# A change to a kernel

A Trainium2 kernel in raw Bass. Each change is traced through the code before it is run; then its result is given, and at the end why.

## The inputs

From the reference program:

~~~python
D_MODEL = 1024
BATCH = 1
SEQ = 256
DEPTH = 1
GRID_W = 64
CTX_LEN = 256
RET_HEADS = 8
RET_QK_DIM = 128
RET_V_DIM = 256
RET_QK = RET_HEADS * RET_QK_DIM
RET_V = RET_HEADS * RET_V_DIM
RET_CHUNK = 128
ROPE_BASE = 10000.0
CONV_DIM = D_MODEL
CONV_WIDTH = 31
N_BRANCHES = 2
N_GROUPS = 4
EXPERTS_PER_GROUP = 8
N_EXPERTS = N_GROUPS * EXPERTS_PER_GROUP
EXPERT_TOP_K = 2
EXPERT_FF = 512
LN_EPS = 1e-5
ALPHA = (2.0 * DEPTH) ** 0.25
BETA = (8.0 * DEPTH) ** -0.25
Q_OFF = 0
K_OFF = Q_OFF + RET_QK
V_OFF = K_OFF + RET_QK
G_OFF = V_OFF + RET_V
GLU_OFF = G_OFF + RET_V
GATE_OFF = GLU_OFF + 2 * CONV_DIM
IN_COLS = GATE_OFF + N_BRANCHES * D_MODEL
EPS = 1e-6
CHUNK = 128
GM_GROUPS = 8
GM_GROUP_DIM = 64
GM_WIDTH = GM_GROUPS * GM_GROUP_DIM
WINDOW = 128
Q_HEADS = 8
KV_HEADS = 2
Q_PER_KV = Q_HEADS // KV_HEADS
HEAD_DIM = 64
ATTN_WIDTH = Q_HEADS * HEAD_DIM
KV_WIDTH = KV_HEADS * HEAD_DIM
REL_BUCKETS = 32
REL_MAX_EXACT = REL_BUCKETS // 2
REL_MAX_DIST = 128
TOP_K = 2
def setup_inputs(seed=0):
    out = dict(first_inputs(seed))
    for name, value in second_inputs(seed + 1).items():
        if name != "x":
            out[name + "_2"] = value
    return out
def setup_inputs(seed=0):
    import zlib
    import numpy as np
    out = dict(_drawn_inputs(seed))
    spreads = {}
    factors = {'b_ada': 6.688,
     'b_in': 5.553,
     'conv_dw_b': 8.0,
     'conv_ln_g': 26.888,
     'conv_ln_b': 50.034,
     'b_conv_out': 39.945,
     'b_mix_out': 13.141,
     'b_router_grp': 23.813,
     'b_router_exp': 27.188,
     'ln2_b': 2.965,
     'attn_norm_g_2': 3.647,
     'gm_v_norm_g_2': 31.41,
     'gm_b_spatial_2': 20.75,
     'attn_sinks_2': 34.176,
     'router_group_b_2': 26.672,
     'router_expert_b_2': 31.264,
     'ln1_b': 3.247,
     'ffn_norm_g_2': 8.0,
     'router_group_w_2': 3.119,
     'router_expert_w_2': 3.538,
     'expert_w_gate_2': 2.738}
    for name, (base, spread) in spreads.items():
        noise = np.random.default_rng([zlib.crc32(name.encode()), seed]).standard_normal(out[name].shape)
        drawn = base * np.exp(spread * noise) if base else spread * noise
        out[name] = __import__('jax').numpy.asarray(drawn.astype(out[name].dtype))
    for name, factor in factors.items():
        out[name] = (out[name] * factor).astype(out[name].dtype)
    return out
~~~

## The kernel

This version passes the check below. Parts that the changes do not touch are left out, as marked.

~~~python
from contextlib import ExitStack
import numpy as np
import concourse.bass as bass
from concourse import mybir
F32 = mybir.dt.float32
ALU = mybir.AluOpType
ACT = mybir.ActivationFunctionType
AX = mybir.AxisListType
P = 128
D = 1024
L = 256
DT = D // P
LT = L // P
HEADS, DV = 8, 256
TAPS = 31
HALO = TAPS // 2
RING = 3
BAYS = 9
SPARE, SPARE_USES = 8, (8, 17, 26)
TAILS = {"moe0": (3, 6, 5), "moe1": (3, 6, 1)}
BLK = 4096
LN_EPS, RMS_EPS = 1e-5, 1e-6
A_JOB = 16
KSCALE = 128 ** -0.5
ALPHA = 2.0 ** 0.25
GROUPS = 4
EXPERTS = (32, 16)
ROUTE_WAIT, RANK_WAIT, ROWS_WAIT = 16, 6, 12
SLOTS, NARROW = 64, 32
OUTSIDE = 4096.0
CHUNKS = (5, 5)
CHUNKS_BEFORE, UNITS_BEFORE = (0, 5), (0, 10)
UNIT_AT = ({3: (5,), 4: (6,), 5: (7,), 6: (8,), 7: (9,)}, {3: (4, 5), 4: (6,), 5: (7,), 6: (8, 9)})
FIXED, LAST_RANK = 3, 12
RANK_OF = (11, 10, 9, 8, 0, 1, 2, 3, 4, 7, 6, 5)
def plan(n):
    if n == 0:
        kinds = ["M"] * (EXPERTS[0] - 1)
    else:
        kinds = ["M", "M", "MN"] + ["MN" if r == 0 else "M" if r <= 5 else "N" for r in RANK_OF]
    steps, last, w = [], {"M": 0, "N": 0}, 0
    for kind in kinds:
        steps.append([])
        for x in kind:
            steps[-1].append((w, x, w - last[x]))
            last[x] = w
            w += 1
    return steps
PLANS = [plan(n) for n in range(2)]
WINDOWS = [sum(len(x) for x in steps) for steps in PLANS]
def scattered_with(n, w):
    return sum(2 if kind == "M" else 8 for step in PLANS[n] for v, kind, _ in step if v <= w)
def capacity(step):
    return sum(SLOTS if kind == "M" else NARROW for _, kind, _ in step)
QH, HD = 8, 64
MASKED = -1e30
def columns(*parts):
# ... lines 58 to 62 left out
VCOLS, NV = columns(("b_q", 8), ("b_k", 8), ("b_za", 8), ("b_zb", 8), ("b_gates", 16),
# ... lines 64 to 67 left out
CCOLS, NC = columns(("ident", 128), ("ones", 128), ("pick", 9), ("cos", 256), ("sin", 256), ("dpos", 512),
                    ("dneg", 512), ("ln2", 512), ("nfb", 512), ("mctx", 4), ("causal", 128), ("tri", 128), ("pcol", 1),
                    ("slot", 130), ("eps", 2), ("fixed", 2 * FIXED),
# ... lines 71 to 76 left out
def make_jobs():
# ... lines 78 to 90 left out
    def experts(n):
        for e in range(EXPERTS[n] - 1):
            for q in range(3):
                jobs.append(dict(src=f"moe{n}", b=3 * e + q, kind="moe", half=0, w=len(loads), i=len(jobs)))
                loads.append(dict(src=f"moe{n}", b=3 * e + q, bay=bay_of(f"moe{n}")))
# ... lines 96 to 117 left out
        before = [v for v in range(w) if loads[v]["bay"] == x["bay"]]
# ... lines 119 to 122 left out
def build(nc, a):
    jobs, J, loads, last_of = make_jobs()
    first_of_moe = [J[f"moe{n}", 0, 0] for n in range(2)]
    with ExitStack() as ctx:
# ... lines 127 to 162 left out
        bst = sb("bst", [P, LT, 18])
# ... lines 164 to 218 left out
        warm = table[:, P - 1:P]
# ... lines 220 to 253 left out
        PARTS_AT = (0, 512, 896, 1024)
        PPt = [p[:, :, :].rearrange("p a n -> p (a n)").rearrange("p (a n) -> p a n", a=LT) for p in PP]
        relb_d = nc.dram_tensor("relb_d", [QH, P, 384], F32, kind="Internal")
        RT, end = columns(("lt", 72), ("cr", 36), ("nc", 36), ("gd", 8), ("e2", 2), ("gm", 2), ("gw", 2), ("cm", 2), ("eq", 8), ("c", 8),
                        ("top", 16), ("idx", 4), ("i8", 16), ("w1", 2), ("w2", 2), ("tmp", 64), ("mean", 4), ("rd", 2), ("nm", 2),
# ... lines 259 to 267 left out
        def r_(name):
            return rt[:, RT[name]:RT[name] + widths[name]]
        def cst(name, n):
            return const[:, CCOLS[name]:CCOLS[name] + n]
# ... lines 272 to 274 left out
            return row[:, RCOLS[name]:RCOLS[name] + n]
        ident, ones = cst("ident", P), cst("ones", P)
        lg = lgs[:, 5, :]
        ld_c, ld_vec, ld_rest, ld_x, ld_wr, ld_xs = (sem(n) for n in ("ld_c", "ld_vec", "ld_rest", "ld_x", "ld_wr", "ld_xs"))
        w_full = [sem(f"w_full{i}") for i in range(BAYS)]
        job_done = sem("job_done")
        pair_free = [sem("pair_free0"), sem("pair_free1")]
        dve_own, act_own = sem("dve_own"), sem("act_own")
        zeroed, silu_c, ada_kept, ada_turned, u_mod, u_ready, u_second = (sem(n) for n in (
            "zeroed", "silu_c", "ada_kept", "ada_turned", "u_mod", "u_ready", "u_second"))
        lg_args, lg_exps = sem("lg_args"), sem("lg_exps")
        sig_ready, rope_done = sem("sig_ready"), sem("rope_done")
        sums_made, seventh, seven_kept = sem("sums_made"), sem("seventh"), sem("seven_kept")
        bias_full = [sem("bias_full0"), sem("bias_full1")]
        dec_arg, dec_ready, eq_ready, sc_ps, p_sb, pc_sb, o_ps, o_kept = (sem(n) for n in (
            "dec_arg", "dec_ready", "eq_ready", "sc_ps", "p_sb", "pc_sb", "o_ps", "o_kept"))
        var_ready, std_ready, g_silu, ret_ready, ret_turned, ret_kept = (sem(n) for n in (
            "var_ready", "std_ready", "g_silu", "ret_ready", "ret_turned", "ret_kept"))
        mix_in = sem("mix_in")
        LN = {k: sem(f"ln_{k}") for k in ("in", "mean", "centred", "squared", "squares", "summed", "rooted", "divided", "out_a", "out_v")}
        def ln_wait(eng, step, value):
            eng.wait_ge(LN[step], value)
        out_done = sem("out_done")
        sums_ps, sums_kept = sem("sums_ps"), sem("sums_kept")
        both_stages = {k: sem(k) for k in (
            "wr_ready", "tile_ps", "tile_in", "rows", "var_in", "root_out", "rs_ready", "exp_in", "exp_out", "hot_ready",
            "ranks", "items_ready", "u_rows", "diag_ready", "bc_ps", "g_ready", "gathered", "x_kept", "bc_kept", "acc_done")}
        moe = []
        for n in range(2):
            moe.append(both_stages | {k: sem(f"{k}{n}") for k in (
                "wg_full", "wu_full", "wd_full", "wu_rest", "wd_rest", "xs_ready", "gate_done", "up_done", "down_done",
                "sg_ready", "hid_ready", "ht_ps", "ht_ready", "y_kept", "s_ready", "scattered", "step")})
        b2 = {k: sem(f"b2_{k}") for k in ("ld", "relb_ps", "relb_sb", "relb_dram", "relb_full", "vvar",
                                          "vstd", "v_ready", "ws_ready", "sp_ps", "a_ready",
                                          "sc_ps", "sc_sb", "p_exp", "p_ready", "p_turned", "p_kept", "b_ps", "b_ready",
                                          "m_ready")}
        n2 = {k: sem(f"n2_{k}") for k in ("centre", "rows_a", "rows_v", "turned", "y_a", "y_v", "sq_a", "sq_v", "sum_ps",
                                          "rooted", "u_scaled", "u2_scaled", "res", "gate_ps", "gate_kept")}
        fin = {k: sem(f"fin_{k}") for k in ("divided", "scaled", "rows")}
        def out_wait(eng):
            ln_wait(eng, "out_a", 1)
            ln_wait(eng, "out_v", 1)
        def ln_say(eng, ins, step, value):
            ins.then_inc(LN[step], 1)
            ln_wait(eng, step, value)
        def w_wait(eng, w):
            eng.wait_ge(w_full[loads[w]["bay"]], (32 if loads[w]["bay"] >= 7 else 16) * (loads[w]["nth"] + 1))
        def tail_bays(n):
            return TAILS[f"moe{n}"]
        piece = [w for w, x in enumerate(loads) if x["src"] == "piece"]
        def glu_at(b, c):
# ... lines 326 to 390 left out
            def link(self, ins):
                self.n += 1
                ins.then_inc(self.sem, 1)
                self.eng.wait_ge(self.sem, self.n)
# ... lines 395 to 398 left out
        def say(eng, ins, sem_, value):
            ins.then_inc(sem_, 1)
            eng.wait_ge(sem_, value)
        block = ctx.enter_context(nc.Block())
        @block.sync
        def _(sp):
            expert = [None]
            def load(w):
# ... lines 407 to 412 left out
                if x["src"] == "moe1" and x["b"] >= 3 * FIXED:
                    step = x["b"] // 3
                    if x["b"] % 3 == 0:
                        if step == FIXED:
                            sp.wait_ge(moe[1]["items_ready"], 2)
# ... lines 418 to 425 left out
            def last_experts(n):
                m, s = moe[n], a[f"w_moe{n}"]
# ... lines 428 to 460 left out
            sp.dma_start(row[:, :], a["rows"].partition_broadcast(P)).then_inc(ld_rest, 16)
# ... lines 462 to 507 left out
            for q, (done, nth) in enumerate((("rows", 1), ("rows", 2), ("rows", 3))):
                sp.wait_ge(fin[done], nth)
# ... lines 510 to 513 left out
        def _(pool):
            nc.gpsimd.memset(idle, 0.0).then_inc(zeroed, 1)
            for n in range(2):
                for q, done in enumerate(("gate_done", "up_done", "down_done")):
                    nc.gpsimd.memset(table[:, 108 + 3 * n + q:109 + 3 * n + q], 0.0).then_inc(moe[n][done], 1)
# ... lines 519 to 543 left out
            pool.wait_ge(fin["scaled"], 1)
            last = Kct[:, 1, 512:1024]
            say(pool, nc.gpsimd.tensor_tensor(last, last, final_row[:, 512:1024], ALU.mult), fin["scaled"], 2)
        @block.scalar
        def _(act):
# ... lines 549 to 552 left out
            def modulate(r, tiles, src, dst):
                for t in tiles:
                    ins = nc.scalar.activation(dst[:, t, :], src[:, t, :], ACT.Identity, bias=modT[:, r, t:t + 1],
# ... lines 556 to 564 left out
            for b in range(4):
# ... lines 566 to 571 left out
                for i in range(2):
                    ins = nc.scalar.activation(raw[:, 2 * (b % 2) + i, :], glu_at(b, 2 + i), ACT.Sigmoid,
                                               bias=col("b_zb", 2 * b + i))
# ... lines 575 to 578 left out
            def raw_copy(r, src, b, bias):
# ... lines 580 to 586 left out
                for i in range(4):
                    ins = nc.scalar.activation(raw[:, i, :], PP[j["pair"]][:, i, :], ACT.Identity,
                                               bias=col(bias, 4 * b + i))
# ... lines 590 to 602 left out
            nfb = cst("nfb", 512)
# ... lines 604 to 607 left out
            def context_decays(h):
# ... lines 609 to 612 left out
                for d, into in enumerate((Eqd, Eqb)):
                    for m in range(LT):
                        ins = nc.scalar.activation(into[:, 2 * (h % 2) + m, :], nfb[:, d * L:(d + 1) * L], ACT.Exp,
                                                   scale=lg[:, 8 * d + h:8 * d + h + 1], bias=wctx[:, m, d, h:h + 1])
# ... lines 617 to 632 left out
            nc.scalar.activation(rstd[:, :], rstd[:, :], ACT.Sqrt).then_inc(std_ready, 1)
# ... lines 634 to 640 left out
            for b in range(4):
                for h in (2 * b, 2 * b + 1):
                    for t in range(LT):
                        o = On[:, t, h * DV:(h + 1) * DV]
                        nc.scalar.activation(o, o, ACT.Identity, scale=rstd[:, t * HEADS + h:t * HEADS + h + 1], bias=mv[:, t, h, 1:2])
# ... lines 646 to 649 left out
            turned_copy(3)
            for b in range(4):
                act.wait_ge(seven_kept, 7 * (S7 + b + 1))
                gate = gates_t[:, :, 512 * b:512 * (b + 1)]
                nc.scalar.activation(gate, gate, ACT.Sigmoid).then_inc(g_silu, 1)
            for half in range(2):
                ln_wait(act, "centred", half + 1)
                h = slice(4 * half, 4 * half + 4)
                nc.scalar.activation(SQ1[:, h, :], conv[:, h, :], ACT.Square).then_inc(LN["squared"], 1)
            nc.scalar.activation(warm, cst("eps", 1), ACT.Sqrt)
            ln_wait(act, "summed", 1)
            nc.scalar.activation(rs[:, :], MB[1][:, 0, :], ACT.Sqrt, bias=cst("eps", 2)[:, 0:1]).then_inc(LN["rooted"], 1)
            for half, out in enumerate(("out_a", "out_v")):
                ln_wait(act, "divided", half + 1)
                for t in range(4 * half, 4 * half + 4):
                    ins = nc.scalar.activation(conv[:, t, :], conv[:, t, :], ACT.Silu, scale=col("conv_g", t), bias=col("conv_lb", t))
                ln_say(act, ins, out, 1)
            for half in range(2):
                act.wait_ge(ret_turned, 5 + half)
                for q in range(2):
                    ins = nc.scalar.activation(m_first[:, 4 * half + 2 * q:4 * half + 2 * q + 2, :], MB[2 * half + q][:, :, :], ACT.Copy)
                ins.then_inc(ret_kept, 1)
            def route_and_experts(n):
                m = moe[n]
                nc.scalar.activation(warm, cst("eps", 1), ACT.Sqrt)
                act.wait_ge(m["var_in"], 2 * n + 1)
                nc.scalar.activation(r_("rd"), r_("rd"), ACT.Sqrt, bias=cst("eps", 2)[:, n:n + 1]).then_inc(m["root_out"], 1)
                act.wait_ge(m["rs_ready"], n + 1)
                for part in (2, 0, 1):
                    for t in range(LT):
                        rows = Kct[:, t, PARTS_AT[part]:PARTS_AT[part + 1]]
                        if n == 0:
                            ins = nc.scalar.activation(rows, row_part(t, part), ACT.Identity, scale=r_("rd")[:, t:t + 1],
                                                       bias=r_("nm")[:, t:t + 1])
                        else:
                            ins = nc.scalar.activation(rows, row_part(t, part), ACT.Copy, scale=r_("rd")[:, t:t + 1])
                ins.then_inc(m["u_rows"], 1)
                act.wait_ge(m["exp_in"], n + 1)
                nc.scalar.activation(r_("gd"), r_("gd"), ACT.Exp)
                nc.scalar.activation(r_("e2"), r_("e2"), ACT.Exp).then_inc(m["exp_out"], 1)
                if n == 0:
                    act.wait_ge(n2["gate_ps"], 1)
                    nc.scalar.activation(gate_row, bank[3], ACT.Copy, scale=float(D)).then_inc(n2["gate_kept"], 1)
                def keep_gathered(unit):
                    act.wait_ge(m["gathered"], UNITS_BEFORE[n] + unit + 1)
                    c, half = unit // 2 - 1, unit % 2
                    src = gathered_at(n, unit)
                    for k in range(4 * half, 4 * half + 4):
                        dst, part = xsc[:, k, c * P:(c + 1) * P], src[:, (k % 4) * P:(k % 4 + 1) * P]
                        if n == 0:
                            ins = nc.scalar.activation(dst, part, ACT.Identity, scale=fold[:, 0, k:k + 1], bias=fold[:, 1, k:k + 1])
# ... lines 701 to 703 left out
                def keep_first(half, expert):
                    if expert == 0:
                        act.wait_ge(m["gathered"], UNITS_BEFORE[n] + half + 1)
                    for k in range(4 * half, 4 * half + 4):
                        part = spread[half][:, (k % 4) * P + SLOTS * expert:(k % 4) * P + SLOTS * (expert + 1)]
                        into = xs[:, k, :] if expert else xsc[:, k, 512:WIDE]
                        if n == 0:
                            ins = nc.scalar.activation(into, part, ACT.Identity, scale=fold[:, 0, k:k + 1], bias=fold[:, 1, k:k + 1])
# ... lines 712 to 738 left out
                job_wait(act, J[f"moe{n}", 0, 0])
# ... lines 740 to 744 left out
                for k in range(E - 1):
                    if k:
                        job_wait(act, J[f"moe{n}", 3 * k, 0])
# ... lines 748 to 762 left out
                    if k in UNIT_AT[n]:
# ... lines 764 to 768 left out
                        for unit in UNIT_AT[n][k]:
# ... lines 770 to 772 left out
                    for nth, (w, kind, _) in enumerate(steps[k + 1] if k + 2 < E else [(WINDOWS[n], "M", 0)]):
                        place = 32 + k + 1 if nth else k + 1
                        at = act.value_load(tab[0:1, place:place + 1], min_val=0, max_val=512)
                        if nth == 0:
                            if n == 0 and k in (1, 3, 5, 7):
                                act.wait_ge(m["x_kept"], k + 3)
                            elif n == 1 and k in (1, 3, 4, 5, 6):
                                act.wait_ge(m["x_kept"], UNITS_BEFORE[1] + 4 + sum(len(UNIT_AT[1][q]) for q in UNIT_AT[1] if q <= k))
                            job_wait(act, J[f"moe{n}", 3 * k + 1, 0])
                        if kind == "M":
                            next_window(at)
                        else:
                            next_window_n(at)
                    if k > 1 and k not in UNIT_AT[n]:
                        for w, kind, _ in steps[k]:
                            if kind == "M":
                                keep_hidden(w)
                            else:
                                keep_hidden_n(w)
                T = act.value_load(tab[0:1, 64:65], min_val=1, max_val=9)
                with act.Fori(0, T) as i:
                    act.wait_ge(m["gate_done"], i + 2)
                    silu_gate(i + WINDOWS[n], 1)
                    at = act.value_load(tab[0:1, bass.ds(i + 97, 1)], min_val=0, max_val=512)
                    act.wait_ge(m["up_done"], i + 2)
                    next_window(at)
                    keep_hidden(i + WINDOWS[n])
            def rows_root(n):
                nc.scalar.activation(warm, cst("eps", 1), ACT.Sqrt)
                act.wait_ge(moe[n]["var_in"], 2 * n + 2)
                nc.scalar.activation(r_("rd"), r_("rd"), ACT.Sqrt, bias=cst("eps", 2)[:, n:n + 1]).then_inc(moe[n]["root_out"], 1)
            route_and_experts(0)
            rows_root(0)
            act.wait_ge(n2["centre"], 1)
            for g in range(2):
                nc.scalar.activation(Kct[:, 0, g * 512:(g + 1) * 512], acc[0][g], ACT.Identity, scale=r_("rd")[:, 0:1],
                                     bias=r_("nm")[:, 0:1]).then_inc(n2["rows_a"], 1)
            for b in (0, 2):
                act.wait_ge(n2["turned"], b + 1)
                for k in (2 * b, 2 * b + 1):
                    ins = nc.scalar.activation(yT[:, k, :], yt_at(k), ACT.Identity, scale=fold[:, 5, k:k + 1], bias=fold[:, 6, k:k + 1])
                ins.then_inc(n2["y_a"], 1)
            for b in (0, 2):
                for k in (2 * b, 2 * b + 1):
                    ins = nc.scalar.activation(hT[:, k, :], yt_at(k), ACT.Identity, scale=col("ln2_g", k), bias=col("ln2_b", k))
            own.link(ins)
            for b in (0, 2):
                nc.scalar.activation(SQ[:, 2 * b:2 * b + 2, :], hT[:, 2 * b:2 * b + 2, :], ACT.Square).then_inc(n2["sq_a"], 1)
            act.wait_ge(n2["sum_ps"], 1)
            nc.scalar.activation(rs[:, :], MB[3][:, 0, :], ACT.Sqrt, bias=cst("eps", 2)[:, 1:2]).then_inc(n2["rooted"], 1)
            def copy_job(src, out, func, b=0, **kw):
                j = J[src, b, 0]
                job_wait(act, j)
                say(act, nc.scalar.activation(out, PP[j["pair"]][:, :, :], func, **kw), pair_free[j["pair"]], j["use"] + 1)
            act.wait_ge(n2["u2_scaled"], 1)
            nc.scalar.activation(gu, gu, ACT.Gelu_apprx_tanh)
            copy_job("v2", raw[:, :, :], ACT.Gelu_apprx_tanh)
            copy_job("q2", q2, ACT.Copy)
            act.wait_ge(b2["vvar"], 1)
            nc.scalar.activation(rs[:, 0:2], rs[:, 0:2], ACT.Sqrt).then_inc(b2["vstd"], 1)
            j = J["kv2", 0, 0]
            job_wait(act, j)
            nc.scalar.activation(k2, PP[j["pair"]][:, 0, :], ACT.Copy, scale=HD ** -0.5)
            say(act, nc.scalar.activation(v2, PP[j["pair"]][:, 2, :], ACT.Copy), pair_free[j["pair"]], j["use"] + 1)
            copy_job("gates2", gT[:, 0:4, :], ACT.Sigmoid, 0)
            for qb in range(2):
                act.wait_ge(b2["sc_sb"], qb + 1)
                w0 = 0 if qb else P
                nc.scalar.activation(Kc[:, :, w0:L], Kc[:, :, w0:L], ACT.Exp)
                nc.scalar.activation(r_("sk"), r_("sk"), ACT.Exp).then_inc(b2["p_exp"], 1)
                copy_job("gates2", gT[:, 4 + 8 * qb:8 + 8 * qb, :], ACT.Sigmoid, 1 + 2 * qb)
                act.wait_ge(b2["p_turned"], qb + 1)
                for q in range(4 if qb else 2):
                    ins = nc.scalar.activation(pT[:, q * 512:(q + 1) * 512], flat(MB[q]), ACT.Copy)
                ins.then_inc(b2["p_kept"], 1)
                if not qb:
                    copy_job("gates2", gT[:, 8:12, :], ACT.Sigmoid, 2)
            route_and_experts(1)
            rows_root(1)
            act.wait_ge(fin["divided"], 1)
            nc.scalar.activation(Kct[:, 1, 512:1024], acc[1][1], ACT.Copy, scale=r_("rd")[:, 1:2]).then_inc(fin["scaled"], 1)
            act.wait_ge(fin["scaled"], 2)
            act.dma_start(a["out"][1, :, 512:1024], Kct[:, 1, 512:1024]).then_inc(out_done, 16)
        @block.tensor
        def _(pe):
            def job(j, tiles=None, between=None):
                w_wait(pe, j["w"])
                if j["use"]:
                    pe.wait_ge(pair_free[j["pair"]], j["use"])
                W, out, kind = W_of(j), PP[j["pair"]], j["kind"]
                if kind == "ada":
                    for k in range(DT):
                        at, late = 32 * (k % 4), j["b"] - 4
                        ins = pe.matmul(out[at:at + 32, 0:2, :].rearrange("p a n -> p (a n)"), sT[:, k, 8 - late:40 - late],
                                        W[:, k * 512:(k + 1) * 512], start=k < 4 and late == 0, stop=k >= 4 and late == 7,
                                        tile_position=(0, at))
                elif kind in ("cm8", "cm8c", "cm4"):
                    K = {"cm4": 4}.get(kind, 8)
                    X = {"cm8": {"mix": m_first, "out2": mT, "u2": yT}.get(j["src"], uT), "cm8c": ucT,
                         "cm4": {"pa": conv[:, 4:8], "pb": Eqd}.get(j["src"])}[kind]
                    width = 4096 // K
                    order = (0, 2, 1, 3) if between is not None else range(4)
                    for nth, c in enumerate(order):
                        at = c * P + (512 * j["half"] if K == 4 else 0)
# ... lines 877 to 941 left out
            def turn_late():
                pe.wait_ge(ada_kept, 5)
                for c in range(4):
                    ins = pe.matmul(PP[J["ada", 11, 0]["pair"]][:, 2, 8 * c:8 * c + 8], adaR[:, 0, c * P:(c + 1) * P], cst("pick", 8),
# ... lines 946 to 1083 left out
            token_products(R7, {4: lambda: mean_of_sums("in", MB[0], "mean")})
# ... lines 1085 to 1094 left out
            def last_projection(n, src):
                m, E = moe[n], EXPERTS[n]
# ... lines 1097 to 1107 left out
                if n == 0:
                    pe.wait_ge(m["wr_ready"], 1)
                    pe.matmul(MB[0][:, 0, 0:72], ones, wsum, start=True, stop=True).then_inc(sums_ps, 1)
                j, raw_at = J[src, 1, 0], PP[J[src, 0, 0]["pair"]]
                def turn(k):
# ... lines 1113 to 1115 left out
                    if k in (3, 5, 7):
                        ins.then_inc(m["rows"], 1)
# ... lines 1118 to 1122 left out
                def between(nth):
                    if nth == 0:
                        pe.wait_ge(m["tile_in"], 8 * n + 4)
# ... lines 1126 to 1129 left out
                        pe.wait_ge(m["wr_ready"], n + 1)
                        route_tiles(0, 4)
                    elif nth == 1:
                        pe.wait_ge(m["tile_in"], 8 * n + 5)
                        turn(4)
                        route_tiles(4, 5)
                    elif nth == 2:
                        pe.wait_ge(m["tile_in"], 8 * n + 6)
                        turn(6)
                    elif nth == 4:
                        pe.wait_ge(m["tile_in"], 8 * n + 7)
                        turn(5)
                        route_tiles(5, 7)
                    else:
                        pe.wait_ge(m["tile_in"], 8 * n + 8)
                        route_tiles(7, 8)
                        turn(7)
                job(j, tiles=m["tile_ps"], between=between)
# ... lines 1148 to 1153 left out
            def route_and_experts(n):
                m, E = moe[n], EXPERTS[n]
                keep_clock(ROUTE_WAIT, bank[2][:, P:2 * P])
                pe.wait_ge(m["hot_ready"], n + 1)
                M, tri = r_("M"), cst("tri", P)
# ... lines 1159 to 1170 left out
                def scatter(t, done=None, first=False):
                    for g in range(2):
                        rows = slice(SLOTS * g, SLOTS * (g + 1))
                        ins = pe.matmul(acc[t][g], S[rows, t * P:(t + 1) * P], ys[rows, :], start=first, stop=done == "acc_done",
# ... lines 1175 to 1177 left out
                def scatter_n(part, before):
                    if before:
                        pe.wait_ge(m["scattered"], before)
                    for t, g in ((part, 0), (part, 2), (1 - part, 1), (1 - part, 3)):
                        rows = slice(NARROW * g, NARROW * (g + 1))
                        pe.matmul(acc[t][g // 2][:, (g % 2) * L:(g % 2 + 1) * L], S_n[rows, t * P:(t + 1) * P], ys_n[rows, :],
# ... lines 1184 to 1272 left out
                for k in range(E - 1):
                    jg, ju, jd = (J[f"moe{n}", 3 * k + q, 0] for q in range(3))
# ... lines 1275 to 1294 left out
                    if n == 1 and k == max(UNIT_AT[1]) + 1:
# ... lines 1296 to 1307 left out
                    else:
# ... lines 1309 to 1313 left out
                        gather_more(UNIT_AT[n].get(k, ()))
# ... lines 1315 to 1363 left out
                for half in range(2):
                    pe.wait_ge(m["y_kept"], T * 2 + (WINDOWS[n] + half))
                    for t in range(LT):
                        for g in range(2):
                            rows = slice(SLOTS * g, SLOTS * (g + 1))
                            ins = pe.matmul(acc[t][g][:, half * L:(half + 1) * L], S[rows, t * P:(t + 1) * P],
                                            ys[rows, half * L:(half + 1) * L], start=False, stop=half == 1, tile_position=(SLOTS * g, 0))
# ... lines 1371 to 1451 left out
        def _(dve):
# ... lines 1453 to 1501 left out
            link(V_.reciprocal(lgs[:, 2, :], lgs[:, 2, :]))
# ... lines 1503 to 1510 left out
            for m in range(LT):
                for d in range(2):
                    ins = V_.tensor_scalar(wctx[:, m, d, :], lg[:, 8 * d:8 * d + 8], cst("mctx", 4)[:, 2 * m + d:2 * m + d + 1],
# ... lines 1514 to 1543 left out
            def rope(r):
                dst = (qT, kT)[r // 2][:, 4 * (r % 2):4 * (r % 2) + 4, :]
                of = raw if r < 2 else dst
                cos4, sin4 = (cst(n, L).unsqueeze(1).to_broadcast([P, 4, L]) for n in ("cos", "sin"))
# ... lines 1548 to 1574 left out
            def decay(h):
                q = 2 * (h % 2)
                f = Ddec[:, q:q + 2, :].rearrange("p a n -> p (a n)")
                link(V_.scalar_tensor_tensor(f, cst("dpos", 512), lg[:, h:h + 1], cst("ln2", 512), ALU.mult, ALU.add))
                say(dve, V_.scalar_tensor_tensor(f, cst("dneg", 512), lg[:, 8 + h:9 + h], f, ALU.mult, ALU.add), dec_arg, h + 1)
# ... lines 1580 to 1583 left out
            def add_product(i, p):
# ... lines 1585 to 1587 left out
                if src == "k":
                    at = lambda half: slice(4 * b + 2 * half, 4 * b + 2 * half + 2)
                    lat, ctx = [kT[:, at(half), :] for half in range(2)], [Kc[:, at(half), :] for half in range(2)]
                    bias = [vec[:, VCOLS["b_k"] + 4 * b + 2 * half:VCOLS["b_k"] + 4 * b + 2 * half + 2].unsqueeze(2).to_broadcast([P, LT, L])
                            for half in range(2)]
                else:
                    at = lambda half: slice(512 * b + 256 * half, 512 * b + 256 * (half + 1))
                    lat, ctx = [Vt[:, :, at(half)] for half in range(2)], [Vct[:, :, at(half)] for half in range(2)]
                    bias = [biasr[:, b % 2, 256 * half:256 * (half + 1)].unsqueeze(1).to_broadcast([P, LT, 256]) for half in range(2)]
                if p < 2:
                    if src == "v":
                        dve.wait_ge(bias_full[b % 2], 16 * (b // 2 + 1))
                    plus, minus = ((ctx[0], bias[0]), (ctx[1], bias[1])) if p == 0 else ((lat[1], bias[1]), (lat[0], bias[0]))
# ... lines 1601 to 1672 left out
            say(dve, V_.tensor_scalar(rstd[:, :].rearrange("p (t h) -> p t h", t=LT), mv[:, :, :, 1], LN_EPS, None, ALU.add),
                var_ready, 1)
            dve.wait_ge(std_ready, 1)
            link(V_.reciprocal(rstd[:, :], rstd[:, :]))
# ... lines 1677 to 1682 left out
            def add_token_product(i, p):
# ... lines 1684 to 1689 left out
                bias = [biasr[:, row_n % 2, 256 * half:256 * (half + 1)] for half in range(2)]
                if p == 0 and src != "ret":
                    dve.wait_ge(bias_full[row_n % 2], 16 * (row_n // 2 + 1))
                    V_.tensor_tensor(bias_step, bias[1], bias[0], ALU.subtract)
                seven_wait(dve, i, p)
                if p == 0:
                    ins = V_.tensor_copy(o11, M) if src == "ret" else V_.tensor_tensor(o11, M, bias[0], ALU.add)
# ... lines 1697 to 1741 left out
            def centre():
                ln_wait(dve, "mean", 1)
# ... lines 1744 to 1750 left out
            def divide():
                ln_wait(dve, "rooted", 1)
                ln_wait(dve, "centred", 2)
                link(V_.reciprocal(rs[:, :], rs[:, :]))
                for half in range(2):
                    h = slice(4 * half, 4 * half + 4)
                    ln_say(dve, V_.tensor_tensor(conv[:, h, :], conv[:, h, :], rs[:, :].unsqueeze(1).to_broadcast([P, 4, L]),
                                                 ALU.mult), "divided", half + 1)
# ... lines 1759 to 1810 left out
            def fold_router(n):
                m, cols = moe[n], GROUPS + EXPERTS[n]
                per_d = lambda x: x.unsqueeze(2).to_broadcast([P, DT, cols])
                if n == 1:
                    g = vec[:, VCOLS["ffn_g"]:VCOLS["ffn_g"] + DT]
                    say(dve, V_.tensor_tensor(wr[1][:, :, :], wr[1][:, :, :], per_d(g), ALU.mult), m["wr_ready"], n + 1)
# ... lines 1817 to 1823 left out
                say(dve, V_.tensor_reduce(wsum[:, 0:36], wr[0][:, :, :].rearrange("p k c -> p c k"), AX.X, ALU.add),
                    m["wr_ready"], n + 1)
# ... lines 1826 to 1829 left out
            def clear_for_experts(n):
                V_.memset(ys, 0.0).then_inc(moe[n]["y_kept"], 1)
                V_.memset(r_("zero"), 0.0)
                V_.memset(xsc[:, :, 512:WIDE], 0.0)
                V_.tensor_copy(wctx[:, 0, 0, 0:2], cst("slot", P + 2)[:, P:P + 2])
            def keep_tile(n, src, t):
                m, j = moe[n], J[src, t // 4, 0]
                if t in (4, 5, 6):
                    dve.wait_ge(m["tile_ps"], 3 * n + {4: 1, 6: 2, 5: 3}[t])
# ... lines 1839 to 1845 left out
                ins.then_inc(m["tile_in"], 1)
                if t % 4 == 3:
                    dve.wait_ge(m["tile_in"], 8 * n + t + 1)
                    dve.sem_inc(pair_free[j["pair"]], 1)
            def row_stats(n, part):
                dve.wait_ge(moe[n]["rows"], 3 * n + part + 1)
# ... lines 1852 to 1854 left out
                    link(ins)
            def rows_in(n, src):
                for t in range(5):
                    keep_tile(n, src, t)
                row_stats(n, 0)
                keep_tile(n, src, 6)
                keep_tile(n, src, 5)
                row_stats(n, 1)
                keep_tile(n, src, 7)
                row_stats(n, 2)
            fold_router(0)
            fold_router(1)
            clear_for_experts(0)
            keep_sums()
            rows_in(0, "mix")
            def route(n):
                m, E = moe[n], EXPERTS[n]
                EG = E // GROUPS
                t2 = lambda x, w: r_(x)[:, 0:LT * w].rearrange("p (t n) -> p t n", t=LT)
                mean = t2("mean", 2)
                for t in range(LT):
                    ins = V_.bn_aggr(mean[:, t, :], bst[:, t, :])
                link(ins)
                if n == 0:
                    say(dve, V_.tensor_copy(r_("rd"), mean[:, :, 1]), m["var_in"], 2 * n + 1)
                else:
                    link(V_.tensor_tensor(r_("rd"), mean[:, :, 0], mean[:, :, 0], ALU.mult))
                    say(dve, V_.tensor_tensor(r_("rd"), r_("rd"), mean[:, :, 1], ALU.add), m["var_in"], 2 * n + 1)
                cols = GROUPS + E
                lt = t2("lt", cols)
                raw_at = PP[J[("mix", "out2")[n], 0, 0]["pair"]]
                if n == 0:
                    for t in range(LT):
                        ins = V_.scalar_tensor_tensor(lt[:, t, :], r_("nc"), mean[:, t, 0:1], raw_at[:, 2 * t, 0:cols], ALU.mult, ALU.add)
                    link(ins)
                dve.wait_ge(m["root_out"], 2 * n + 1)
                link(V_.reciprocal(r_("rd"), r_("rd")))
                for t in range(LT):
                    ins = V_.scalar_tensor_tensor(lt[:, t, :], raw_at[:, 2 * t, 0:cols] if n else lt[:, t, :], r_("rd")[:, t:t + 1],
                                                  rowc("rb1", cols) if n else r_("cr"), ALU.mult, ALU.add)
                if n == 0:
                    V_.scalar_tensor_tensor(r_("nm"), mean[:, :, 0], -1.0, r_("rd"), ALU.mult, ALU.mult).then_inc(m["rs_ready"], 1)
                    link(ins)
                else:
                    say(dve, ins, m["rs_ready"], n + 1)
                lg4 = lt[:, :, 0:GROUPS]
                le = lt[:, :, GROUPS:GROUPS + E].rearrange("p t (g n) -> p t g n", g=GROUPS)
                eq, c = t2("eq", GROUPS), t2("c", GROUPS)
                over_g = lambda x: r_(x).unsqueeze(2).to_broadcast([P, LT, GROUPS])
                link(V_.tensor_reduce(r_("gm"), lg4, AX.X, ALU.max))
                link(V_.tensor_tensor(eq, lg4, over_g("gm"), ALU.is_equal))
                link(V_.scalar_tensor_tensor(c, eq, -64.0, cst("slot", GROUPS).unsqueeze(1).to_broadcast([P, LT, GROUPS]), ALU.mult, ALU.add))
                link(V_.tensor_reduce(r_("cm"), c, AX.X, ALU.min))
                link(V_.tensor_tensor(eq, c, over_g("cm"), ALU.is_gt))
                tmp = r_("tmp")[:, 0:LT * E].rearrange("p (t n) -> p t n", t=LT)
                link(V_.scalar_tensor_tensor(tmp.rearrange("p t (g n) -> p t g n", g=GROUPS), eq.unsqueeze(3).to_broadcast([P, LT, GROUPS, EG]),
                                             MASKED, le, ALU.mult, ALU.add))
                top, i8 = t2("top", 8), t2("i8", 8).bitcast(mybir.dt.uint32)
                for t in range(LT):
                    ins = V_.max(top[:, t, :], tmp[:, t, :])
                link(ins)
# ... lines 1916 to 1921 left out
                iota = cst("slot", P)
                link(V_.tensor_tensor(r_("A")[:, 0:4 * E].rearrange("p (q n) -> p q n", q=4), iota[:, 0:E].unsqueeze(1).to_broadcast([P, 4, E]),
                                      r_("idx").unsqueeze(2).to_broadcast([P, 4, E]), ALU.is_equal))
                say(dve, V_.tensor_tensor(t2("M", E), A[:, 0], A[:, 1], ALU.add), m["hot_ready"], n + 1)
                V_.tensor_tensor(t2("gd", GROUPS), lg4, over_g("gm"), ALU.subtract)
                say(dve, V_.tensor_tensor(r_("e2"), top[:, :, 1], top[:, :, 0], ALU.subtract), m["exp_in"], n + 1)
# ... lines 1928 to 1953 left out
                def sort_experts():
# ... lines 1955 to 1957 left out
                    link(V_.tensor_tensor(order_of, along(o_("rank")), across(cst("step_rank", R)), ALU.is_equal))
# ... lines 1959 to 1962 left out
                def sorted_places():
# ... lines 1964 to 1969 left out
                    link(V_.tensor_tensor(fits[:, FIXED:E], fits[:, FIXED:E], cst("step_cap", R), ALU.min))
# ... lines 1971 to 1976 left out
                    for nth, (name, of) in enumerate((("base", "step_base"), ("cap", "step_cap"))):
                        link(V_.tensor_tensor(order_by, by_expert, along(cst(of, R)), ALU.mult))
                        V_.tensor_copy(o_(name)[:, 0:FIXED], cst("fixed", 2 * FIXED)[:, nth * FIXED:(nth + 1) * FIXED])
# ... lines 1980 to 2026 left out
                def first_hidden():
                    job_wait(dve, J[f"moe{n}", 1, 0])
# ... lines 2029 to 2063 left out
                dve.wait_ge(m["exp_out"], n + 1)
                link(V_.tensor_reduce(r_("gw"), t2("gd", GROUPS), AX.X, ALU.add))
                link(V_.scalar_tensor_tensor(r_("w1"), r_("e2"), 1.0, r_("gw"), ALU.add, ALU.mult))
                link(V_.reciprocal(r_("w1"), r_("w1")))
# ... lines 2068 to 2084 left out
                if n == 0:
                    dve.wait_ge(n2["gate_ps"], 1)
                    V_.tensor_tensor(stat_diag, ident.unsqueeze(1).to_broadcast([P, 4, P]),
                                     rt[:, RT["rd"]:RT["rd"] + 4].unsqueeze(2).to_broadcast([P, 4, P]), ALU.mult)
                else:
                    link(V_.reciprocal(r_("mx")[:, 0:LT], r_("rd")))
# ... lines 2091 to 2141 left out
                for k in range(E - 1):
                    if k:
                        job_wait(dve, J[f"moe{n}", 3 * k + 1, 0])
# ... lines 2145 to 2152 left out
                    job_wait(dve, J[f"moe{n}", 3 * k + 2, 0])
# ... lines 2154 to 2161 left out
                        dve.wait_ge(m["bc_kept"], 2 + n)
                        placing()
                    elif n == 0 and 2 <= k < 10:
                        residual(k - 2)
                done = scattered_with(n, WINDOWS[n] - 2)
                T = dve.value_load(tab[0:1, 64:65], min_val=1, max_val=9)
                with dve.Fori(0, T) as i:
                    k = i + WINDOWS[n]
                    dve.wait_ge(m["up_done"], i + 2)
                    hidden(k, k)
                    dve.wait_ge(m["scattered"], i * 2 + (done + 2))
                    placing(k)
                    for half in range(2):
                        dve.wait_ge(m["down_done"], i * 2 + (2 + half))
                        keep_y_half(half)
                for t in range(LT):
                    for g in range(2):
                        dve.wait_ge(m["acc_done"], 4 * n + 2 * t + g + 1)
                        ins = V_.bn_stats(bst[:, t, 6 * g:6 * g + 6], acc[t][g])
                link(ins)
                for t in range(LT):
                    ins = V_.bn_aggr(mean[:, t, :], bst[:, t, 0:12])
                link(ins)
                if n == 0:
                    say(dve, V_.tensor_copy(r_("rd"), mean[:, :, 1]), m["var_in"], 2 * n + 2)
                else:
                    link(V_.tensor_tensor(r_("rd"), mean[:, :, 0], mean[:, :, 0], ALU.mult))
                    say(dve, V_.tensor_tensor(r_("rd"), r_("rd"), mean[:, :, 1], ALU.add), m["var_in"], 2 * n + 2)
                dve.wait_ge(m["root_out"], 2 * n + 2)
                if n == 0:
                    link(V_.reciprocal(r_("rd"), r_("rd")))
                    V_.scalar_tensor_tensor(r_("nm"), mean[:, :, 0], -1.0, r_("rd"), ALU.mult, ALU.mult).then_inc(n2["centre"], 1)
                    for g in range(2):
                        V_.tensor_scalar(Kct[:, 1, g * 512:(g + 1) * 512], acc[1][g], mean[:, 1, 0:1], r_("rd")[:, 1:2],
                                         ALU.subtract, ALU.mult).then_inc(n2["rows_v"], 1)
                else:
                    say(dve, V_.reciprocal(r_("rd"), r_("rd")), fin["divided"], 1)
                    dve.wait_ge(b2["ld"], 16 * 13)
                    for t, g in ((0, 0), (0, 1), (1, 0)):
                        V_.scalar_tensor_tensor(Kct[:, t, g * 512:(g + 1) * 512], acc[t][g], r_("rd")[:, t:t + 1],
                                                final_row[:, g * 512:(g + 1) * 512], ALU.mult, ALU.mult).then_inc(fin["rows"], 1)
            route(0)
            for b in (1, 3):
                dve.wait_ge(n2["turned"], b + 1)
                for k in (2 * b, 2 * b + 1):
                    ins = V_.tensor_scalar(yT[:, k, :], yt_at(k), fold[:, 5, k:k + 1], fold[:, 6, k:k + 1], ALU.mult, ALU.add)
                ins.then_inc(n2["y_v"], 1)
            for b in (1, 3):
                for k in (2 * b, 2 * b + 1):
                    ins = V_.tensor_scalar(hT[:, k, :], yt_at(k), col("ln2_g", k), col("ln2_b", k), ALU.mult, ALU.add)
            link(ins)
            for b in (1, 3):
                h = slice(2 * b, 2 * b + 2)
                ins = V_.tensor_tensor(SQ[:, h, :], hT[:, h, :], hT[:, h, :], ALU.mult)
            link(ins)
            link(V_.tensor_tensor(SQ[:, 2:4, :], SQ[:, 2:4, :], SQ[:, 6:8, :], ALU.add))
            for i, b in enumerate((0, 2)):
                dve.wait_ge(n2["sq_a"], i + 1)
                link(V_.tensor_tensor(SQ[:, 2:4, :], SQ[:, 2:4, :], SQ[:, 2 * b:2 * b + 2, :], ALU.add))
            V_.tensor_tensor(SQ[:, 2, :], SQ[:, 2, :], SQ[:, 3, :], ALU.add).then_inc(n2["sq_v"], 1)
            dve.wait_ge(n2["rooted"], 1)
            link(V_.reciprocal(rs[:, :], rs[:, :]))
# ... lines 2224 to 2236 left out
            say(dve, V_.tensor_tensor(ws, ws, cst("causal", P).unsqueeze(1).to_broadcast([P, 8, P]), ALU.mult), b2["ws_ready"], 1)
# ... lines 2238 to 2245 left out
            say(dve, V_.tensor_scalar(rs[:, 0:2], mv[:, :, 0, 1], RMS_EPS, None, ALU.add), b2["vvar"], 1)
            dve.wait_ge(b2["vstd"], 1)
            link(V_.reciprocal(rs[:, 0:2], rs[:, 0:2]))
# ... lines 2249 to 2254 left out
            for q in range(2):
                bias = flat(Ph)[:, 0:512].rearrange("p (a t) -> p a t", a=4)[:, 2 * q:2 * q + 2, :]
                ins = V_.tensor_tensor(aT[:, 2 * q:2 * q + 2, :].rearrange("p a (c t) -> p a c t", c=2),
                                       MB[q][:, :, :].rearrange("p a (c t) -> p a c t", c=2),
                                       bias.unsqueeze(2).to_broadcast([P, 2, LT, P]), ALU.add)
# ... lines 2260 to 2262 left out
            for qb in range(2):
# ... lines 2264 to 2281 left out
                link(V_.reciprocal(r_("den"), r_("den")))
# ... lines 2283 to 2313 left out
def constants():
# ... lines 2315 to 2339 left out
    put("eps", np.broadcast_to(np.array([LN_EPS, RMS_EPS]), (P, 2)))
# ... lines 2341 to 2350 left out
def layout(i):
# ... lines 2352 to 2368 left out
    d["rows"] = np.concatenate([i["ret_decay_fwd"][0], i["ret_decay_bwd"][0], i["b_router_grp"][0], i["b_router_exp"][0],
# ... lines 2370 to 2414 left out
~~~

## The check

Each version is built for the chip and then run in the instruction-level simulator with its race detector on. The run must end, and the outputs must be finite and agree with the reference within bounds. A version can fail by a data race, a semaphore race, a deadlock, NaN or inf, wrong values, a read of memory that it has not written, or a refusal by the build. The simulator fills memory that was never written with NaN and refuses most reads of bytes that still belong to an earlier tile. The race detector takes semaphore waits and drains, with what follows from them, as order. Queue order serves between TensorE's matmuls and transposes, except in the row-tile case below; on another engine it does not order a compute instruction's write after an earlier compute instruction's read, whatever the distance. It also counts as data races, when nothing orders them, two engines on one PSUM bank and 32-partition quadrant, reads included; two matmuls from different row tiles of one tiling mode into one bank and quadrant; and two Pool instructions in which different Q7 cores both read or both write the same 16 partitions, the cores being counted from each operand's start partition. A wait on an engine's compute instruction covers its earlier compute instructions. Most reads of SBUF or PSUM bytes last written under another tensor's name are refused, padding included.

## Change 1, to the kernel above

~~~diff
--- before.py
+++ after.py
@@ -297,7 +297,7 @@
         out_done = sem("out_done")
         sums_ps, sums_kept = sem("sums_ps"), sem("sums_kept")
         both_stages = {k: sem(k) for k in (
-            "wr_ready", "tile_ps", "tile_in", "rows", "var_in", "root_out", "rs_ready", "exp_in", "exp_out", "hot_ready",
+            "wr_ready", "tile_ps", "tile_in", "rows", "rs_ready", "exp_in", "exp_out", "hot_ready",
             "ranks", "items_ready", "u_rows", "diag_ready", "bc_ps", "g_ready", "gathered", "x_kept", "bc_kept", "acc_done")}
         moe = []
         for n in range(2):
@@ -671,9 +671,6 @@
                 ins.then_inc(ret_kept, 1)
             def route_and_experts(n):
                 m = moe[n]
-                nc.scalar.activation(warm, cst("eps", 1), ACT.Sqrt)
-                act.wait_ge(m["var_in"], 2 * n + 1)
-                nc.scalar.activation(r_("rd"), r_("rd"), ACT.Sqrt, bias=cst("eps", 2)[:, n:n + 1]).then_inc(m["root_out"], 1)
                 act.wait_ge(m["rs_ready"], n + 1)
                 for part in (2, 0, 1):
                     for t in range(LT):
@@ -797,12 +794,7 @@
                     act.wait_ge(m["up_done"], i + 2)
                     next_window(at)
                     keep_hidden(i + WINDOWS[n])
-            def rows_root(n):
-                nc.scalar.activation(warm, cst("eps", 1), ACT.Sqrt)
-                act.wait_ge(moe[n]["var_in"], 2 * n + 2)
-                nc.scalar.activation(r_("rd"), r_("rd"), ACT.Sqrt, bias=cst("eps", 2)[:, n:n + 1]).then_inc(moe[n]["root_out"], 1)
             route_and_experts(0)
-            rows_root(0)
             act.wait_ge(n2["centre"], 1)
             for g in range(2):
                 nc.scalar.activation(Kct[:, 0, g * 512:(g + 1) * 512], acc[0][g], ACT.Identity, scale=r_("rd")[:, 0:1],
@@ -848,7 +840,6 @@
                 if not qb:
                     copy_job("gates2", gT[:, 8:12, :], ACT.Sigmoid, 2)
             route_and_experts(1)
-            rows_root(1)
             act.wait_ge(fin["divided"], 1)
             nc.scalar.activation(Kct[:, 1, 512:1024], acc[1][1], ACT.Copy, scale=r_("rd")[:, 1:2]).then_inc(fin["scaled"], 1)
             act.wait_ge(fin["scaled"], 2)
@@ -1876,10 +1867,11 @@
                     ins = V_.bn_aggr(mean[:, t, :], bst[:, t, :])
                 link(ins)
                 if n == 0:
-                    say(dve, V_.tensor_copy(r_("rd"), mean[:, :, 1]), m["var_in"], 2 * n + 1)
+                    link(V_.tensor_scalar(r_("rd"), mean[:, :, 1], LN_EPS, -0.5, ALU.add, ALU.mult))
                 else:
                     link(V_.tensor_tensor(r_("rd"), mean[:, :, 0], mean[:, :, 0], ALU.mult))
-                    say(dve, V_.tensor_tensor(r_("rd"), r_("rd"), mean[:, :, 1], ALU.add), m["var_in"], 2 * n + 1)
+                    link(V_.tensor_tensor(r_("rd"), r_("rd"), mean[:, :, 1], ALU.add))
+                    link(V_.tensor_scalar(r_("rd"), r_("rd"), RMS_EPS, -0.5, ALU.add, ALU.mult))
                 cols = GROUPS + E
                 lt = t2("lt", cols)
                 raw_at = PP[J[("mix", "out2")[n], 0, 0]["pair"]]
@@ -1887,8 +1879,6 @@
                     for t in range(LT):
                         ins = V_.scalar_tensor_tensor(lt[:, t, :], r_("nc"), mean[:, t, 0:1], raw_at[:, 2 * t, 0:cols], ALU.mult, ALU.add)
                     link(ins)
-                dve.wait_ge(m["root_out"], 2 * n + 1)
-                link(V_.reciprocal(r_("rd"), r_("rd")))
                 for t in range(LT):
                     ins = V_.scalar_tensor_tensor(lt[:, t, :], raw_at[:, 2 * t, 0:cols] if n else lt[:, t, :], r_("rd")[:, t:t + 1],
                                                   rowc("rb1", cols) if n else r_("cr"), ALU.mult, ALU.add)
@@ -2183,19 +2173,17 @@
                     ins = V_.bn_aggr(mean[:, t, :], bst[:, t, 0:12])
                 link(ins)
                 if n == 0:
-                    say(dve, V_.tensor_copy(r_("rd"), mean[:, :, 1]), m["var_in"], 2 * n + 2)
+                    link(V_.tensor_scalar(r_("rd"), mean[:, :, 1], LN_EPS, -0.5, ALU.add, ALU.mult))
                 else:
                     link(V_.tensor_tensor(r_("rd"), mean[:, :, 0], mean[:, :, 0], ALU.mult))
-                    say(dve, V_.tensor_tensor(r_("rd"), r_("rd"), mean[:, :, 1], ALU.add), m["var_in"], 2 * n + 2)
-                dve.wait_ge(m["root_out"], 2 * n + 2)
+                    link(V_.tensor_tensor(r_("rd"), r_("rd"), mean[:, :, 1], ALU.add))
                 if n == 0:
-                    link(V_.reciprocal(r_("rd"), r_("rd")))
                     V_.scalar_tensor_tensor(r_("nm"), mean[:, :, 0], -1.0, r_("rd"), ALU.mult, ALU.mult).then_inc(n2["centre"], 1)
                     for g in range(2):
                         V_.tensor_scalar(Kct[:, 1, g * 512:(g + 1) * 512], acc[1][g], mean[:, 1, 0:1], r_("rd")[:, 1:2],
                                          ALU.subtract, ALU.mult).then_inc(n2["rows_v"], 1)
                 else:
-                    say(dve, V_.reciprocal(r_("rd"), r_("rd")), fin["divided"], 1)
+                    say(dve, V_.tensor_scalar(r_("rd"), r_("rd"), RMS_EPS, -0.5, ALU.add, ALU.mult), fin["divided"], 1)
                     dve.wait_ge(b2["ld"], 16 * 13)
                     for t, g in ((0, 0), (0, 1), (1, 0)):
                         V_.scalar_tensor_tensor(Kct[:, t, g * 512:(g + 1) * 512], acc[t][g], r_("rd")[:, t:t + 1],
~~~

### Trace

1. Hunks in order.
- Semaphores: `var_in` and `root_out` leave `both_stages`.
- ACT `route_and_experts`: drops the warm `Sqrt`, the `var_in` wait, and the `Sqrt` on `r_("rd")` that increments `root_out`.
- ACT `rows_root` is deleted with both calls.
- DVE `route`, first statistics: `rd` gets a `tensor_scalar` with `-0.5, ALU.add, ALU.mult`. The `var_in` increments become `link`.
- DVE `route`: the `root_out` wait and the reciprocal go.
- DVE end of `route`: the same replacement. For n == 1 the last write of `rd` carries `fin["divided"]`.
No PSUM bank, shape or index changes.

2. Does any wait on the removed semaphores remain? Old ACT waits on `var_in` were 1, 2, 3 and 4, at `2 * n + 1` and `2 * n + 2`. All four sites are deleted. Old DVE waits on `root_out` had the same four values, and both source lines are deleted. The increments go with them. Left-out lines could name either key and cannot be checked, but every printed use is gone and balanced. No deadlock appears here.

3. Is ACT still ordered behind the DVE write of `rd` before using it as a scale? For n = 0, `rd` is written and linked, then `nm` is computed with `.then_inc(m["rs_ready"], 1)`. ACT waits `rs_ready` >= 1. A wait on that DVE instruction covers the earlier `rd` write. For n = 1, `say(dve, ins, m["rs_ready"], n + 1)` brings it to 2 after the logits, and ACT waits for 2. This order is closed.

4. What did `root_out` order the other way, ACT before DVE?
- Stage 0: ACT reads `rd` and `nm` for the `Kct` rows and increments `u_rows`. Later, before the row statistics, DVE waits `m["exp_out"]`, n + 1. Its increment sits on an ACT instruction after those rows, so ACT's reads are covered. The end-of-route writes of `rd` and `nm` therefore follow them.
- Between stages: ACT reads `tab` in the expert loop, then writes `Kct[:, 0]` with `rows_a`. PE must have those rows to make the turned tiles, and DVE waits `n2["turned"]` at 2 and 4. The PE side of `rows_a` is left out. Independently, DVE waits `n2["sq_a"]` at 1 and 2, which ACT increments after the whole expert loop. That orders stage 1 writes after stage 0's ACT reads.

5. Does the end of `route` keep its order? For n = 0, `centre` rides on the `nm` instruction, after the linked `rd`. ACT waits `n2["centre"]` >= 1 and reads `rd`, `nm`, `acc[0][g]`; DVE reads `acc[1][g]`, other tensors. For n = 1, `divided` is incremented by the last `rd` write and DVE also waits on it. ACT then takes `acc[1][1]` while DVE takes (0,0), (0,1), (1,0). The bn_stats reads are finished through `link(ins)`. No new bank conflict.

6. Are the new instructions legal? Input `mean[:, :, 1]` is [128, 2] in SBUF, output `rd` is [128, 2] in SBUF, and both scalars are fp32 immediates. The same two-operation form is used with `ALU.subtract, ALU.mult` a few lines below. In-place use for n = 1 is element for element on two elements, with a `link` before it. The variance input is linked after `bn_aggr`. Nothing unwritten is read.

7. The table side: `warm` loses writes, but it was a dummy output over column 127 of `table`. No printed line reads it for a value. ScalarE's next functions are Identity, Copy and Exp. The Trainium skill's page on ScalarE activation LUTs says the back end places a load before each activation that needs one, so the missing warm-up costs no correctness.

8. What number lands in `rd`? Old path: variance v, then `Sqrt` with bias eps, then reciprocal, giving 1/sqrt(v + eps). New path: `tensor_scalar(in, LN_EPS, -0.5, ALU.add, ALU.mult)` computes (v + eps) * (-0.5). With v = 1 the old value is 1.0 and the new one is -0.5. With v = 4 they are 0.5 and -2.0. An exponent of -0.5 needs a power operation, and the printed second operation is `mult`. Is there a later reciprocal or square root that mends it? `link(V_.reciprocal(r_("rd"), r_("rd")))` is deleted at the router and at the n = 0 end. At the n = 1 end the reciprocal was replaced too. ACT uses `scale=r_("rd")[:, t:t + 1]` directly. Nothing mends it.

9. Follow the value. At the router, logits become raw times a negative number plus the bias row, so groups and experts can change. `nm` is -mean*rd with the same wrong `rd`, so rows stay centred but are scaled by -v/2. The last step writes `Kct = acc * rd * final_row` for three quarters. ACT and Pool do the fourth with the same `rd`. An RMS-normalised output should have unit mean square before the gain. Here each row with mean square s comes out as -0.5 * s * sqrt(s), with the opposite sign to `acc`. Magnitude 1 needs s near 1.6, which cannot hold on all rows, and the sign would need every `acc` row to be negated as well.

10. Could NaN, inf or a trip-count failure come first? v + eps is positive, so `rd` is finite and nonzero, and `V_.reciprocal(r_("mx")[:, 0:LT], r_("rd"))` stays finite. Router exponents take differences from the maximum: `gd` subtracts `gm`, and `e2` subtracts `top[0]`, both at most 0. `rs` from `ACT.Sqrt` is the root of a mean of squares plus eps. The changed routing alters window counts: 256 tokens times 2 choices is 512 items, or 8 windows of 64 if concentrated, with the loop limit at 9. How `T` is formed is left out, so an overrun is possible but not shown. Wrong scale grows values by small powers, far from the fp32 limit.

11. Weighing: order, legality and semaphore balance hold in the printed lines. The multiplication by -0.5 in place of an inverse square root is certain on every schedule and reaches the output directly. The run is forecast to end with finite outputs that miss the reference widely. NaN or a bound on the loop count remains a smaller possibility.

Verdict before the run: it gives wrong values (chance of passing: 2 in 100).

### Result

The version produced NaN or inf.

~~~text
NonfiniteError: bst has 121 nonfinite elements, 7.877604166666667%
~~~

## Trying a fix

Step 8 names the fault: `-0.5, ALU.add, ALU.mult` leaves -(v + eps)/2 in `rd` instead of the inverse square root. The 121 nonfinite elements in `bst` are statistics likely fed by values so mis-scaled. All four places need `ALU.pow` as second operation.

~~~diff
--- before.py
+++ after.py
@@ -1868,9 +1868,9 @@
                 link(ins)
                 if n == 0:
-                    link(V_.tensor_scalar(r_("rd"), mean[:, :, 1], LN_EPS, -0.5, ALU.add, ALU.mult))
+                    link(V_.tensor_scalar(r_("rd"), mean[:, :, 1], LN_EPS, -0.5, ALU.add, ALU.pow))
                 else:
                     link(V_.tensor_tensor(r_("rd"), mean[:, :, 0], mean[:, :, 0], ALU.mult))
                     link(V_.tensor_tensor(r_("rd"), r_("rd"), mean[:, :, 1], ALU.add))
-                    link(V_.tensor_scalar(r_("rd"), r_("rd"), RMS_EPS, -0.5, ALU.add, ALU.mult))
+                    link(V_.tensor_scalar(r_("rd"), r_("rd"), RMS_EPS, -0.5, ALU.add, ALU.pow))
                 cols = GROUPS + E
                 lt = t2("lt", cols)
@@ -2174,5 +2174,5 @@
                 link(ins)
                 if n == 0:
-                    link(V_.tensor_scalar(r_("rd"), mean[:, :, 1], LN_EPS, -0.5, ALU.add, ALU.mult))
+                    link(V_.tensor_scalar(r_("rd"), mean[:, :, 1], LN_EPS, -0.5, ALU.add, ALU.pow))
                 else:
                     link(V_.tensor_tensor(r_("rd"), mean[:, :, 0], mean[:, :, 0], ALU.mult))
@@ -2184,5 +2184,5 @@
                                          ALU.subtract, ALU.mult).then_inc(n2["rows_v"], 1)
                 else:
-                    say(dve, V_.tensor_scalar(r_("rd"), r_("rd"), RMS_EPS, -0.5, ALU.add, ALU.mult), fin["divided"], 1)
+                    say(dve, V_.tensor_scalar(r_("rd"), r_("rd"), RMS_EPS, -0.5, ALU.add, ALU.pow), fin["divided"], 1)
                     dve.wait_ge(b2["ld"], 16 * 13)
                     for t, g in ((0, 0), (0, 1), (1, 0)):
~~~

With the power as second operation, `rd` holds (v + eps) to the power -0.5, the value that `Sqrt` and `reciprocal` gave, on a positive base. Waits and increments stay as in the change. The remaining risks are that the build lacks `ALU.pow`, since no printed line uses it, and that the removed `root_out` waits also ordered something in left-out lines, which the early nonfinite stop would have hidden. Both look small. Chance of passing: 87 in 100.

The patched version was refused by the build.

~~~text
DOES NOT COMPILE: (TensorScalarPtr: I-9815)Source Kernel "kernel:"File "kernel.py",line 1870 [INTERNAL_ERROR] [NCC_IXCG864] ISA check failed
 6# 0x000055FAE1CDE59B in bin/walrus_driver
[cut]
~~~

### A second try, on top of the first

The first try read the arithmetic fault rightly, but its patch fell short: the build refuses it before any run. Line 1870 is the first changed `tensor_scalar`, with `LN_EPS, -0.5, ALU.add, ALU.pow`. The message calls it `TensorScalarPtr` and ends `ISA check failed`, NCC_IXCG864; its tail is cut. The same instruction with `ALU.mult` built, so the power operation is what differs, and the other three sites share it. This repair is to give 1/sqrt(v + eps) on VectorE from operations that already build. Averaging s with x/s reaches sqrt(x) from any positive start, and one `reciprocal` inverts it. `gm` and `cm` are two columns wide, and each printed use is on VectorE within one `route`, finished before its end and rewritten before the next read, so they can serve as scratch.

~~~diff
--- before.py
+++ after.py
@@ -1859,4 +1859,12 @@
             keep_sums()
             rows_in(0, "mix")
+            def inverse_root():
+                x, s, q = r_("rd"), r_("gm"), r_("cm")
+                link(V_.tensor_scalar(s, x, 0.5, 0.5, ALU.mult, ALU.add))
+                for turn in range(12):
+                    link(V_.reciprocal(q, s))
+                    link(V_.scalar_tensor_tensor(q, q, 0.5, x, ALU.mult, ALU.mult))
+                    link(V_.scalar_tensor_tensor(s, s, 0.5, q, ALU.mult, ALU.add))
+                return V_.reciprocal(x, s)
             def route(n):
                 m, E = moe[n], EXPERTS[n]
@@ -1868,9 +1876,10 @@
                 link(ins)
                 if n == 0:
-                    link(V_.tensor_scalar(r_("rd"), mean[:, :, 1], LN_EPS, -0.5, ALU.add, ALU.pow))
+                    link(V_.tensor_scalar(r_("rd"), mean[:, :, 1], LN_EPS, None, ALU.add))
                 else:
                     link(V_.tensor_tensor(r_("rd"), mean[:, :, 0], mean[:, :, 0], ALU.mult))
                     link(V_.tensor_tensor(r_("rd"), r_("rd"), mean[:, :, 1], ALU.add))
-                    link(V_.tensor_scalar(r_("rd"), r_("rd"), RMS_EPS, -0.5, ALU.add, ALU.pow))
+                    link(V_.tensor_scalar(r_("rd"), r_("rd"), RMS_EPS, None, ALU.add))
+                link(inverse_root())
                 cols = GROUPS + E
                 lt = t2("lt", cols)
@@ -2174,5 +2183,6 @@
                 link(ins)
                 if n == 0:
-                    link(V_.tensor_scalar(r_("rd"), mean[:, :, 1], LN_EPS, -0.5, ALU.add, ALU.pow))
+                    link(V_.tensor_scalar(r_("rd"), mean[:, :, 1], LN_EPS, None, ALU.add))
+                    link(inverse_root())
                 else:
                     link(V_.tensor_tensor(r_("rd"), mean[:, :, 0], mean[:, :, 0], ALU.mult))
@@ -2184,5 +2194,6 @@
                                          ALU.subtract, ALU.mult).then_inc(n2["rows_v"], 1)
                 else:
-                    say(dve, V_.tensor_scalar(r_("rd"), r_("rd"), RMS_EPS, -0.5, ALU.add, ALU.pow), fin["divided"], 1)
+                    link(V_.tensor_scalar(r_("rd"), r_("rd"), RMS_EPS, None, ALU.add))
+                    say(dve, inverse_root(), fin["divided"], 1)
                     dve.wait_ge(b2["ld"], 16 * 13)
                     for t, g in ((0, 0), (0, 1), (1, 0)):
~~~

Every operation used already stands in printed lines, so the build should accept them. Twelve averagings from (1 + x)/2 settle to fp32 accuracy for x between about 1e-5 and 1e5, and each step is linked. The risks are a left-out reader of `gm` or `cm` on another engine, a variance outside that range, a left-out use of the link count, and an order lost with `root_out`. Each looks small, and a pass is the likelier end. Chance of passing: 86 in 100.

The patched version passed the check.

The pass confirms that 1/sqrt(v + eps) was the missing value and that VectorE can supply it; the patched version was not run on a chip. The patch cures the fault and keeps the ScalarE handshake removed. It gives up the single-instruction form for a chain of 38 instructions per use, after the one that adds eps, with a limited range of variance. That no left-out line reads `gm` or `cm` on another engine was a guess. No hunk was tested alone.

## Why change 1 failed

The rule is arithmetic in the code: everything downstream takes `rd` as 1/sqrt(v + eps), and an exponent cannot be passed as a factor. Before the change, ScalarE's `Sqrt` with its bias and VectorE's `V_.reciprocal` supplied that value, with `var_in` and `root_out` ordering the two engines.

A row of spread a is otherwise scaled to about a³/2 instead of 1, at the router and again at the close of each stage, and the experts' product of gate and up roughly squares it in between. The message's share fits the closing statistics: 121 is 7.8776 percent of 1536, which is 128 partitions times the 12 columns of `bst[:, t, 0:12]`. Likely `bn_stats` over `acc` overflowed fp32 in its squared terms; the stage is not named, nor whether `acc` was already nonfinite.

The first try met a second rule: the build's ISA check has to accept the operation on the engine named, and it refused this VectorE `tensor_scalar` with `ALU.pow`.

A chip would be harmed too: the failing version's formula is wrong on any machine, whatever the exact place of overflow, though no chip run is shown.

The trace in hindsight. Step 8 found the faulty multiplication. Step 10 lost the forecast with "Wrong scale grows values by small powers, far from the fp32 limit". No magnitude was carried through the chain; step 9 worked one out for a single normalisation only.

The printed code chains them. If a is the spread and weights and residuals are ignored, the router's rows go as a³/2, expert output as a⁶/4, stage 0's closing rows as a¹⁸/2⁷, stage 1's expert output as a¹⁰⁸/2⁴⁴, and its squares as a²¹⁶/2⁸⁸. A spread of 2 then reaches 2¹²⁸, about 3.4 × 10³⁸, which is the fp32 limit. This estimate is crude and not run, but it refutes "small powers".

Step 10 also called `rd` finite because v + eps is positive, which presumes a finite v. Step 11 took over its error in forecasting finite outputs. The possible `T` overrun was never established.

Steps 2 to 5 found order and semaphore balance closed without the handshake. The patched version also runs without it and passed.

To carry over. When a change breaks a normalisation factor in a chained network, carry the wrong scale through every later product and repeated stage, up to the squares in the statistics, before choosing finite wrong values over overflow.
